# A change to a kernel

A Trainium2 kernel in Tile. Each change is traced through the code before it is run; then its result is given, and at the end why.

## The inputs

From the reference program:

~~~python
D_MODEL = 1024
BATCH = 1
SEQ = 256
DEPTH = 2
CHUNK = 64
Q_BLOCK = 128
MEM_LEN = 256
A_HEADS = 8
A_HEAD_DIM = 64
A_LEFT_CHUNKS = 8
A_BAND = (A_LEFT_CHUNKS + 1) * CHUNK
A_REL_MIN = -(CHUNK - 1)
A_REL_MAX = 256
A_REL_SIZE = A_REL_MAX - A_REL_MIN + 1
B_HEADS = 8
B_Q_LORA = 384
B_KV_LORA = 256
B_NOPE = 64
B_ROPE = 32
B_V = 64
ROPE_BASE = 10000.0
C_HEADS = 8
C_HEAD_DIM = 64
N_BRANCHES = 3
BRANCH_WIDTH = 512
A_COLS = 3 * A_HEADS * A_HEAD_DIM
B_COLS = B_Q_LORA + B_KV_LORA + B_ROPE
C_COLS = 3 * C_HEADS * C_HEAD_DIM
GATE_COLS = N_BRANCHES * D_MODEL
IN_COLS = A_COLS + B_COLS + C_COLS + C_HEADS + GATE_COLS
XA_HEADS = 4
XA_HEAD_DIM = 128
FFN_HIDDEN = ((8 * D_MODEL // 3 + 255) // 256) * 256
LN_EPS = 1e-5
RMS_EPS = 1e-6
kernel_name = "hybrid_chunk_causal_gated_encoder"
~~~

The reference program's inputs, by name, type and shape:

~~~text
x: float32 [1, 256, 1024]
mem: float32 [1, 256, 1024]
positions: int32 [1, 256]
ln_mix_g: float32 [2, 1024]
ln_mix_b: float32 [2, 1024]
w_in: float32 [2, 1024, 6824]
b_gate: float32 [2, 3, 1024]
b_forget: float32 [2, 8]
a_rel_bias: float32 [2, 8, 320]
b_q_norm: float32 [2, 384]
b_kv_norm: float32 [2, 256]
b_w_uq: float32 [2, 384, 768]
b_w_ukv: float32 [2, 256, 1024]
w_branch: float32 [2, 3, 512, 1024]
w_mix_out: float32 [2, 1024, 1024]
ln_xa_g: float32 [2, 1024]
ln_xa_b: float32 [2, 1024]
xa_w_q: float32 [2, 1024, 512]
xa_w_kv: float32 [2, 1024, 1024]
xa_w_o: float32 [2, 512, 1024]
ln_ffn_g: float32 [2, 1024]
ln_ffn_b: float32 [2, 1024]
ffn_w_gu: float32 [2, 1024, 5632]
ffn_w_down: float32 [2, 2816, 1024]
~~~

## The kernel

This version passes the check below. Parts that the changes do not touch are left out, as marked.

~~~python
import math
from contextlib import ExitStack
import concourse.bass as bass
import concourse.tile as tile
from concourse import mybir
from concourse.masks import make_identity
from concourse._compat import with_exitstack
F32 = mybir.dt.float32
F32R = mybir.dt.float32r
I32 = mybir.dt.int32
AF = mybir.ActivationFunctionType
ALU = mybir.AluOpType
AX = mybir.AxisListType
P = 128
L = 2
D = 1024
T = 256
KT = D // P
H = 8
DH = 64
REL = 320
QL = 384
KVL = 256
NOPE = 64
ROPE = 32
QD = NOPE + ROPE
XH = 4
FF = 2816
FT = FF // P
MAGIC = 12582912.0
NEG = -1.0e30
PRIO = 400
ALPHA = (2 * L) ** 0.25
LN_EPS = 1e-5
RMS_EPS = 1e-6
C_A = 0
C_CQ = 1536
C_CKV = C_CQ + QL
C_KR = C_CKV + KVL
C_C = C_KR + ROPE
C_F = C_C + 1536
C_G = C_F + H
class Chunks:
    def __init__(self, nc, raw_pool, split_pool, slot_pool, ahead_load, ahead_split):
        self.nc, self.raw_pool, self.split_pool, self.slot_pool = nc, raw_pool, split_pool, slot_pool
        self.plan, self.raw, self.parts = [], {}, {}
        self.loaded = self.split = self.used = 0
        self.ahead_load, self.ahead_split = ahead_load, ahead_split
    def add(self, kts, cols, pieces, slots=None):
        self.plan.append((kts, cols, pieces, slots))
    def _load(self, i):
        kts, cols, pieces, _ = self.plan[i]
        t = self.raw_pool.tile([P, kts, cols], F32, tag="raw", name=f"raw{i}")
        at = 0
        for src in pieces:
            w = src.shape[1]
            src = src.rearrange("(k p) n -> p k n", p=P)
            for k in range(0, kts, 2 if i < 2 else kts):
                e = k + (2 if i < 2 else kts)
                self.nc.sync.dma_start(t[:, k:e, at : at + w], src[:, k:e, :])
            at += w
        self.raw[i] = t
    def _split(self, i):
        kts, cols, _, slots = self.plan[i]
        raw = self.raw.pop(i)
        pool, tags = (self.split_pool, ("hi", "lo")) if slots is None else (self.slot_pool, slots)
        hi = pool.tile([P, kts, cols], F32R, tag=tags[0], name=f"hi{i}")
        lo = pool.tile([P, kts, cols], F32R, tag=tags[1], name=f"lo{i}")
        for h in range(2):
            c = (slice(None), slice(None), slice(h * cols // 2, (h + 1) * cols // 2))
            if kts % 2 == 0:
                c = (slice(None), slice(h * kts // 2, (h + 1) * kts // 2))
            self.nc.scalar.copy(hi[c], raw[c])
            self.nc.vector.tensor_tensor(
                out=lo[c], in0=raw[c], in1=hi[c].bitcast(F32), op=ALU.subtract
            )
        self.parts[i] = (hi, lo)
    def prefetch(self):
        n = len(self.plan)
        while self.loaded < min(n, self.used + self.ahead_load):
            self._load(self.loaded)
            self.loaded += 1
        while self.split < min(n, self.used + self.ahead_split, self.loaded):
            self._split(self.split)
            self.split += 1
    def next(self):
        i = self.used
        self.used += 1
        self.prefetch()
        while self.split <= i:
            if self.loaded <= self.split:
                self._load(self.loaded)
                self.loaded += 1
            self._split(self.split)
            self.split += 1
        return self.parts.pop(i)
@with_exitstack
def encoder_kernel(
# ... lines 99 to 103 left out
):
    nc = tc.nc
    mm = nc.tensor.matmul
    pool = lambda name, bufs, **kw: ctx.enter_context(tc.tile_pool(name=name, bufs=bufs, **kw))
    const = pool("const", 1)
    resid = pool("resid", 1)
    big = pool("big", 1)
    tmp = pool("tmp", 3)
    vals = pool("vals", 2)
    med = pool("med", 2)
    bcast = pool("bcast", 1)
    probs = pool("probs", 3)
    small = pool("small", 4)
    gate = pool("gate", 2)
    rawp = pool("rawp", 3)
    splitp = pool("splitp", 3)
    dram = pool("dram", 2, space=bass.MemoryType.DRAM)
    ps_mm = pool("ps_mm", 4, space=bass.MemoryType.PSUM)
    ps_at = pool("ps_at", 4, space=bass.MemoryType.PSUM)
    def bank(name):
        return ps_mm.tile([P, 512], F32, tag="mm", name=name)
    def abank(name):
        return ps_at.tile([P, 512], F32, tag="at", name=name)
    def bigtile(slot, name, dt=F32):
        return big.tile([P, 8, T], dt, tag=f"s{slot}", name=name)
    W = Chunks(nc, rawp, splitp, big, 5, 2)
# ... lines 130 to 170 left out
    for t in range(2):
        xt = resid.tile([P, D], F32, tag=f"x{t}", name=f"x{t}")
        for h in range(2):
            c = slice(512 * h, 512 * (h + 1))
            nc.sync.dma_start(xt[:, c], x_in[0, t * P : (t + 1) * P, c])
        x.append(xt)
        if t == 0:
            ident = const.tile([P, P], F32, tag="ident", name="ident")
            make_identity(nc, ident)
            W.ahead_load = 1
            W.prefetch()
    W.ahead_load = 5
    W.prefetch()
    nhalf = const.tile([P, 2], F32, tag="nhalf", name="nhalf")
    nc.gpsimd.memset(nhalf, -0.5)
    mask_b = const.tile([P, 384], F32, tag="mask_b", name="mask_b")
    nc.gpsimd.memset(mask_b, 0.0)
    nc.gpsimd.memset(mask_b[0:64, 64:128], NEG)
    nc.gpsimd.memset(mask_b[0:64, 320:384], NEG)
    tri = const.tile([P, T], F32, tag="tri", name="tri")
    nc.gpsimd.memset(tri, 1.0)
# ... lines 192 to 195 left out
    cc = const.tile([P, 2, ROPE], F32, tag="cc", name="cc")
    ss = const.tile([P, 2, ROPE], F32, tag="ss", name="ss")
    def rotary_tables():
        half = ROPE // 2
        pos_i = const.tile([P, 2], I32, tag="pos_i", name="pos_i")
        nc.sync.dma_start(pos_i, positions)
        pos = const.tile([P, 2], F32, tag="pos", name="pos")
        nc.vector.tensor_copy(pos, pos_i)
        freq = const.tile([P, half], F32, tag="freq", name="freq")
        for i in range(half):
            nc.gpsimd.memset(freq[:, i : i + 1], 10000.0 ** (-i / half))
        halfpi = const.tile([P, 1], F32, tag="halfpi", name="halfpi")
        nc.gpsimd.memset(halfpi, math.pi / 2)
        ang = const.tile([P, 2, half], F32, tag="ang", name="ang")
        for t in range(2):
            nc.vector.tensor_scalar(
                out=ang[:, t], in0=freq, scalar1=pos[:, t : t + 1], scalar2=None, op0=ALU.mult
            )
        n = const.tile([P, 2, half], F32, tag="turn", name="turn")
        nh = const.tile([P, 2, half], F32, tag="turn_h", name="turn_h")
        nc.vector.tensor_scalar(
            out=n, in0=ang, scalar1=1.0 / (2 * math.pi), scalar2=MAGIC, op0=ALU.mult, op1=ALU.add
        )
        nc.vector.tensor_scalar(out=n, in0=n, scalar1=MAGIC, scalar2=None, op0=ALU.subtract)
        nc.vector.tensor_scalar(
            out=nh, in0=n, scalar1=1.0 / 4096, scalar2=MAGIC, op0=ALU.mult, op1=ALU.add
        )
        nc.vector.tensor_scalar(
            out=nh, in0=nh, scalar1=MAGIC, scalar2=4096.0, op0=ALU.subtract, op1=ALU.mult
        )
        nc.vector.tensor_tensor(out=n, in0=n, in1=nh, op=ALU.subtract)
        c1 = 6.28125
        c2 = round((2 * math.pi - c1) * 2**20) / 2**20
        c3 = 2 * math.pi - c1 - c2
        for c in (c1, c2, c3):
            for part in (nh, n):
                nc.vector.scalar_tensor_tensor(
                    out=ang, in0=part, scalar=-c, in1=ang, op0=ALU.mult, op1=ALU.add
                )
        lim = 3.1415925
        nc.vector.tensor_scalar(
            out=ang, in0=ang, scalar1=lim, scalar2=-lim, op0=ALU.min, op1=ALU.max
        )
        nc.scalar.activation(ss[:, :, half:], ang, AF.Sin)
        nc.vector.scalar_tensor_tensor(
            out=n, in0=ang, scalar=-1.0, in1=ang, op0=ALU.mult, op1=ALU.max
        )
        nc.scalar.activation(cc[:, :, 0:half], n, AF.Sin, bias=halfpi, scale=-1.0)
        nc.vector.tensor_copy(cc[:, :, half:], cc[:, :, 0:half])
        nc.vector.tensor_scalar(
            out=ss[:, :, 0:half], in0=ss[:, :, half:], scalar1=-1.0, scalar2=None, op0=ALU.mult
        )
    xTh = const.tile([P, KT, T], F32R, tag="xTh", name="xTh")
    xTl = const.tile([P, KT, T], F32R, tag="xTl", name="xTl")
    def split_out(hi, lo, ps):
        nc.scalar.copy(hi, ps)
        nc.vector.tensor_tensor(out=lo, in0=ps, in1=hi.bitcast(F32), op=ALU.subtract)
    def transpose_in(src, hi, lo, t, name):
        with tc.high_priority(PRIO):
            transpose_in_(src, hi, lo, t, name)
    def transpose_in_(src, hi, lo, t, name):
        for g in range(2):
            ps = abank(f"{name}_t{t}{g}")
            for k in range(4):
                nc.tensor.transpose(
                    ps[:, k * P : (k + 1) * P], src[:, (4 * g + k) * P : (4 * g + k + 1) * P], ident
                )
            split_out(
                hi[:, 4 * g : 4 * g + 4, t * P : (t + 1) * P],
                lo[:, 4 * g : 4 * g + 4, t * P : (t + 1) * P],
                ps.rearrange("p (k q) -> p k q", k=4),
            )
    def ws(ps, w, m, k0, act, kts, start=True, stop=True):
        hi, lo = w
        ah, al = act
        for k in range(kts):
            c = slice(m * P, (m + 1) * P)
            mm(ps, hi[:, k, c], ah[:, k0 + k, :], start=start and k == 0, stop=False)
            mm(ps, hi[:, k, c], al[:, k0 + k, :], start=False, stop=False)
            mm(ps, lo[:, k, c], ah[:, k0 + k, :], start=False, stop=stop and k == kts - 1)
    def as_(ps, w, c, k0, act, t, kts, start=True, stop=True):
        hi, lo = w
        ah, al = act
        s = slice(t * P, (t + 1) * P)
        for k in range(kts):
            mm(ps, ah[:, k0 + k, s], hi[:, k, c], start=start and k == 0, stop=False)
            mm(ps, ah[:, k0 + k, s], lo[:, k, c], start=False, stop=False)
            mm(ps, al[:, k0 + k, s], hi[:, k, c], start=False, stop=stop and k == kts - 1)
    def rstd(dst, src, scale, eps):
        nc.gpsimd.tensor_scalar(
            out=dst, in0=src, scalar1=scale, scalar2=eps, op0=ALU.mult, op1=ALU.add
        )
        nc.gpsimd.tensor_tensor(out=dst, in0=dst, in1=nhalf[:, 0 : dst.shape[1]], op=ALU.pow)
    def load_gains(g, b, name):
        gt = med.tile([P, D], F32, tag="med", name=f"{name}_g")
        bt = med.tile([P, D], F32, tag="med", name=f"{name}_b")
        nc.sync.dma_start(gt, g.partition_broadcast(P))
        nc.sync.dma_start(bt, b.partition_broadcast(P))
        return gt, bt
    def norm_residual(t, ps, gb, name, last=False):
        with tc.high_priority(PRIO):
            norm_residual_(t, ps, gb, name, last)
    def norm_residual_(t, ps, gb, name, last):
        g, b = gb
        xt = x[t]
        st = small.tile([P, 2, 6], F32, tag="st", name=f"{name}_st{t}")
# ... lines 302 to 307 left out
        mv = small.tile([P, 2], F32, tag="mv", name=f"{name}_mv{t}")
        nc.vector.bn_aggr(mv, st.rearrange("p a b -> p (a b)"))
        r = small.tile([P, 1], F32, tag="r", name=f"{name}_r{t}")
# ... lines 311 to 324 left out
    xT = (xTh, xTl)
    def softmax_head(name, s, bias0, bias1, scale):
        p = probs.tile([P, 512], F32, tag="p", name=f"{name}_p")
        nm = small.tile([P, 2], F32, tag="nm", name=f"{name}_nm")
        sm = small.tile([P, 2], F32, tag="sm", name=f"{name}_sm")
        for i, (c, bias) in enumerate(((slice(0, 128), bias0), (slice(128, 384), bias1))):
            nc.vector.tensor_tensor_reduce(
                out=p[:, c], in0=s[:, c], in1=bias, scale=-scale, scalar=3.0e38,
                op0=ALU.add, op1=ALU.min, accum_out=nm[:, i : i + 1],
            )
            nc.scalar.activation(
                p[:, c], p[:, c], AF.Exp, bias=nm[:, i : i + 1], scale=-1.0,
                accum_out=sm[:, i : i + 1],
            )
        nc.vector.reciprocal(sm, sm)
        for i, c in enumerate((slice(0, 128), slice(128, 384))):
            nc.vector.tensor_scalar(
                out=p[:, c], in0=p[:, c], scalar1=sm[:, i : i + 1], scalar2=None, op0=ALU.mult
            )
        return p
    class Heads:
        def __init__(self, name, q, k, v, bias, scale, y):
            self.name, self.q, self.k, self.v, self.bias = name, q, k, v, bias
            self.scale, self.y, self.h, self.o, self.p = scale, y, 0, None, None
        def step(self):
            h = self.h
            if h > H:
                return False
            self.h += 1
            nm = f"{self.name}{h}"
            pt = None
            if h > 0:
                ps = abank(f"{nm}_ptps")
                for i in range(3):
                    c = slice(i * P, (i + 1) * P)
                    nc.tensor.transpose(ps[:, c], self.p[:, c], ident)
                pt = probs.tile([P, 512], F32, tag="pt", name=f"{nm}_pt", bufs=2)
                nc.vector.tensor_copy(pt[:, 0:384], ps[:, 0:384])
            if h < H:
                q, k = self.q(h), self.k(h)
                s = abank(f"{nm}_s")
                mm(s[:, 0:128], q[:, 0:128], k[:, 0:128], start=True, stop=True)
                mm(s[:, 128:384], q[:, 128:256], k, start=True, stop=True)
                b0, b1 = self.bias(h)
                self.p = softmax_head(nm, s, b0, b1, self.scale)
            if h > 0:
                h -= 1
                if h % 2 == 0:
                    self.o = abank(f"{nm}_o")
                rows = slice(64 * (h % 2), 64 * (h % 2) + 64)
                c = slice(h * DH, (h + 1) * DH)
                mm(self.o[rows, 0:256], self.v[0][:, c], pt[:, 0:256], start=True, stop=False)
                mm(self.o[rows, 128:256], self.v[1][:, c], pt[:, 256:384], start=False, stop=True)
                if h % 2 == 1:
                    split_out(self.y[:, h // 2, :], self.y[:, 4 + h // 2, :], self.o[:, 0:256])
            return True
    pending = []
    def heads(n):
        while n and pending:
            if pending[0].step():
                n -= 1
            else:
                pending.pop(0)
    def flush(hd):
        while hd.h <= H:
            heads(1)
    def mixer(l, finish):
        name = f"l{l}"
        qg = bcast.tile([P, QL + KVL], F32, tag="qg", name=name + "qg")
        nc.sync.dma_start(qg[:, 0:QL], b_q_norm[l].partition_broadcast(P))
        nc.sync.dma_start(qg[:, QL:], b_kv_norm[l].partition_broadcast(P))
        bf = bcast.tile([P, H], F32, tag="bf", name=name + "bf")
        nc.sync.dma_start(bf, b_forget[l].partition_broadcast(P))
        hb = bcast.tile([P, 24], F32, tag="hb", name=name + "hb")
        nc.sync.dma_start(hb, b_gate[l])
        nc.vector.tensor_scalar(out=hb, in0=hb, scalar1=0.5, scalar2=None, op0=ALU.mult)
        rel = bigtile(1, name + "rel")
        nc.gpsimd.memset(rel[0:64, :, 0:64], NEG)
# ... lines 403 to 427 left out
        cns, kpe, logf = [], [], small.tile([P, 2, H], F32, tag="logf", name=name + "logf")
        z = small.tile([P, 2, H], F32, tag="z", name=name + "z")
        e = small.tile([P, 2, H], F32, tag="e", name=name + "e")
        for t in range(2):
            cn = tmp.tile([P, 768], F32, tag="tmp", name=f"{name}cn{t}")
            sq = small.tile([P, 2], F32, tag="sq", name=f"{name}sq{t}")
            rs = small.tile([P, 2], F32, tag="rs", name=f"{name}rs{t}")
# ... lines 435 to 443 left out
            kp = small.tile([P, ROPE], F32, tag="kp", name=f"{name}kp{t}")
            kq = small.tile([P, ROPE], F32, tag="kq", name=f"{name}kq{t}")
# ... lines 446 to 457 left out
        nc.scalar.activation(e, e, AF.Ln, bias=1.0)
# ... lines 459 to 475 left out
        fq = small.tile([P, 2, H], F32, tag="fq", name=name + "fq")
        fk = bigtile(4, name + "fk")
        def forget_sums():
            fq_ps = abank(name + "fq")
            mm(fq_ps[:, 0:8], tri[:, 0:128], logf[:, 0, :], start=True, stop=True)
            mm(fq_ps[:, 8:16], tri[:, 128:256], logf[:, 0, :], start=True, stop=False)
            mm(fq_ps[:, 8:16], tri[:, 0:128], logf[:, 1, :], start=False, stop=True)
            nc.vector.tensor_copy(fq.rearrange("p a b -> p (a b)"), fq_ps[:, 0:16])
            fr_ps = abank(name + "fr")
            mm(fr_ps[0:8, 0:256], logf[:, 0, :], tri, start=True, stop=False)
            mm(fr_ps[0:8, 128:256], logf[:, 1, :], tri[:, 0:128], start=False, stop=True)
            fr = gate.tile([H, T], F32, tag="fb", name=name + "fr")
            nc.vector.tensor_scalar(
                out=fr, in0=fr_ps[0:8, 0:256], scalar1=-1.0, scalar2=None, op0=ALU.mult
            )
            fd = dram.tile([H, T], F32, tag="fd", name=name + "fd")
            nc.sync.dma_start(fd, fr)
            nc.sync.dma_start(
                fk.rearrange("p a b -> p (a b)"), fd.rearrange("a b -> (a b)").partition_broadcast(P)
            )
        def qk_pairs(dst, tag):
            for c in range(4):
                w = W.next()
                ps = bank(f"{name}{tag}{c}")
                for m in range(2):
                    ws(ps[:, m * T : (m + 1) * T], w, m, 0, xT, 8)
                nc.scalar.mul(
                    dst[:, 2 * c : 2 * c + 2, :], ps.rearrange("p (m q) -> p m q", m=2),
                    DH**-0.5 if c < 2 else 1.0,
                )
                yield
        def values(tag):
            w0, w1 = W.next(), W.next()
            v = vals.tile([P, 2, 512], F32, tag="v", name=f"{name}{tag}")
            for t in range(2):
                ps = bank(f"{name}{tag}{t}")
                as_(ps, w0, slice(0, 512), 0, xT, t, 4, True, False)
                as_(ps, w1, slice(0, 512), 4, xT, t, 4, False, True)
                nc.scalar.copy(v[:, t, :], ps)
            return [v[:, 0, :], v[:, 1, :]]
        qka = bigtile(0, name + "qka")
        for c, _ in enumerate(qk_pairs(qka, "a")):
            if c == 3:
                latents_in()
        va = values("va")
        ya, yb, yc = (bigtile(i, name + "y" + s, F32R) for i, s in ((7, "a"), (8, "b"), (3, "c")))
        def pair(t, off):
            return lambda h: t[64 * (h % 2) : 64 * (h % 2) + 64, off + h // 2, :]
        ha = Heads(
            name + "a", pair(qka, 0), pair(qka, 4), va,
            lambda h: (rel[:, h, 127::-1], rel[:, h, ::-1]), 1.0, ya,
        )
        pending.append(ha)
        heads(1)
        forget_sums()
        def heads_in(src, dst, tag):
            for hp in range(4):
                ps = abank(f"{name}{tag}bT{hp}")
                for i in range(2):
                    for t in range(2):
                        nc.tensor.transpose(
                            ps[0:QD, (2 * i + t) * P : (2 * i + t + 1) * P],
                            src[t][:, 2 * hp + i, :], ident,
                        )
                nc.scalar.copy(
                    dst[0:QD, 2 * hp : 2 * hp + 2, :], ps[0:QD].rearrange("p (m q) -> p m q", m=2)
                )
        qb, kb = bigtile(5, name + "qb"), bigtile(6, name + "kb")
        qtok = [tmp.tile([P, H, QD], F32, tag="tmp", name=f"{name}qt{t}") for t in range(2)]
        for c in range(2):
            w = W.next()
            for t in range(2):
# ... lines 548 to 552 left out
                ra = small.tile([P, 4, ROPE], F32, tag="ra", name=f"{name}ra{c}{t}", bufs=2)
                rb = small.tile([P, 4, ROPE], F32, tag="rb", name=f"{name}rb{c}{t}", bufs=2)
                bc = lambda z: z.unsqueeze(1).broadcast_to([P, 4, z.shape[1]])
                nc.vector.tensor_tensor(
                    out=ra, in0=v[:, :, NOPE:QD], in1=bc(cc[:, t]), op=ALU.mult
                )
                nc.vector.tensor_tensor(
                    out=rb[:, :, 0:16], in0=v[:, :, NOPE + 16 : QD], in1=bc(ss[:, t, 0:16]), op=ALU.mult
                )
                nc.vector.tensor_tensor(
                    out=rb[:, :, 16:32], in0=v[:, :, NOPE : NOPE + 16], in1=bc(ss[:, t, 16:32]), op=ALU.mult
                )
                nc.vector.tensor_tensor(out=qtok[t][:, hs, NOPE:QD], in0=ra, in1=rb, op=ALU.add)
            heads(1)
        w = W.next()
        vb = vals.tile([P, 2, 512], F32, tag="v", name=f"{name}vb")
        ktok = [tmp.tile([P, H, QD], F32, tag="tmp", name=f"{name}kt{t}") for t in range(2)]
        for t in range(2):
            for c in range(2):
                ps = bank(f"{name}ukv{c}{t}")
                as_(ps, w, slice(512 * c, 512 * (c + 1)), 0, (cTh[:, 3:5], cTl[:, 3:5]), t, 2)
                v = ps.rearrange("p (h d) -> p h d", h=4)
                hs = slice(4 * c, 4 * c + 4)
                nc.scalar.copy(ktok[t][:, hs, 0:NOPE], v[:, :, 0:NOPE])
                nc.vector.tensor_copy(
                    vb[:, t, 256 * c : 256 * (c + 1)].rearrange("p (h d) -> p h d", h=4),
                    v[:, :, NOPE:128],
                )
            nc.gpsimd.tensor_copy(
                ktok[t][:, :, NOPE:QD], kpe[t].unsqueeze(1).broadcast_to([P, H, ROPE])
            )
        heads_in(qtok, qb, "q")
        heads(1)
        qkc = bigtile(2, name + "qkc")
        for c, _ in enumerate(qk_pairs(qkc, "c")):
            heads(1)
            if c == 0:
                heads_in(ktok, kb, "k")
        flush(ha)
        vc = values("vc")
        def forget_bias(h):
            fb = gate.tile([P, 512], F32, tag="fb", name=f"{name}fb{h}")
            nc.gpsimd.tensor_scalar(
                out=fb[:, 0:128], in0=fk[:, h, 0:128], scalar1=fq[:, 0, h : h + 1], scalar2=None,
                op0=ALU.add,
            )
            nc.gpsimd.tensor_scalar(
                out=fb[:, 128:384], in0=fk[:, h, :], scalar1=fq[:, 1, h : h + 1], scalar2=None,
                op0=ALU.add,
            )
            diag = fb.rearrange("p (a b) -> p a b", a=2)[:, :, 0:128]
            nc.gpsimd.affine_select(
                out=diag, in_=diag, pattern=[[0, 2], [-1, 128]], compare_op=ALU.is_ge,
                fill=NEG, base=0, channel_multiplier=1,
            )
            return fb[:, 0:128], fb[:, 128:384]
        hbr = Heads(
            name + "b", lambda h: qb[0:QD, h, :], lambda h: kb[0:QD, h, :], [vb[:, 0, :], vb[:, 1, :]],
            lambda h: (mask_b[:, 0:128], mask_b[:, 128:384]), QD**-0.5, yb,
        )
        hc = Heads(name + "c", pair(qkc, 0), pair(qkc, 4), vc, forget_bias, 1.0, yc)
        pending.extend([hbr, hc])
        acc = bigtile(0, name + "acc")
        mh, ml = bigtile(5, name + "mh", F32R), bigtile(6, name + "ml", F32R)
        for n, (hd, y) in enumerate(((ha, ya), (hbr, yb), (hc, yc))):
            flush(hd)
            for c in range(4):
                if n == 2 and c == 1:
                    memory_in(l)
                w = W.next()
                gps = bank(f"{name}g{n}{c}")
                for m in range(2):
                    ws(gps[:, m * T : (m + 1) * T], w, m, 0, xT, 8)
                    if m == 0:
                        heads(1)
                th = gate.tile([P, 2, T], F32, tag="th", name=f"{name}th{n}{c}")
                for m in range(2):
                    col = n * 8 + 2 * c + m
                    nc.scalar.activation(
                        th[:, m, :], gps[:, m * T : (m + 1) * T], AF.Tanh,
                        bias=hb[:, col : col + 1], scale=0.5,
                    )
                if c % 2 == 0:
                    wb = W.next()
                pps = bank(f"{name}p{n}{c}")
                for m in range(2):
                    ws(pps[:, m * T : (m + 1) * T], wb, 2 * (c % 2) + m, 0, (y[:, 0:4], y[:, 4:8]), 4)
                    if m == 0:
                        heads(1)
                v = pps.rearrange("p (m q) -> p m q", m=2)
                a = acc[:, 2 * c : 2 * c + 2, :]
                dst = a if n == 0 else th
                nc.vector.scalar_tensor_tensor(
                    out=dst, in0=th, scalar=1.0, in1=v, op0=ALU.add, op1=ALU.mult
# ... lines 647 to 657 left out
        return out_proj(4, (mh, ml), 2, gb, name + "mix")
    def out_proj(chunks, act, kts, gb, name, last=False, tail=2, inside=False):
        ps = [[bank(f"{name}o{t}{h}") for h in range(2)] for t in range(2)]
        def part(w, i, t, h):
            a = act(i) if callable(act) else (act[0][:, kts * i :], act[1][:, kts * i :])
            as_(
                ps[t][h], w, slice(512 * h, 512 * (h + 1)), 0, a, t, kts,
                i == 0, i == chunks - 1,
            )
        def finish(t):
            if not last:
                transpose_in(x[t], xTh, xTl, t, name)
        for i in range(chunks - tail):
            w = W.next()
            for t in range(2):
                for h in range(2):
                    part(w, i, t, h)
        rest = [W.next() for _ in range(tail)]
        for t in range(2):
            for h in range(2):
                for j, w in enumerate(rest):
                    if inside and (t, h, j) == (1, 1, tail - 1):
                        finish(0)
                    part(w, chunks - tail + j, t, h)
            norm_residual(t, ps[t], gb, name, last)
        return finish
    memory = {}
    def memory_in(l):
        name = f"x{l}"
        memh, meml = bigtile(1, name + "memh", F32R), bigtile(8, name + "meml", F32R)
        mt = big.tile([P, 2, D], F32, tag="s4", name=name + "mem")
        nc.sync.dma_start(mt, mem[0].rearrange("(t p) d -> p t d", p=P))
        for t in range(2):
            transpose_in(mt[:, t], memh, meml, t, name + "m")
        memory[l] = (memh, meml)
    def cross(l, finish):
        name = f"x{l}"
        gb = load_gains(ln_xa_g[l], ln_xa_b[l], name)
        memT = memory[l]
        qk = bigtile(2, name + "qk")
        def project(i, act, scale, after=()):
            for c in range(2):
                w = W.next()
                ps = bank(f"{name}qk{i}{c}")
                for m in range(2):
                    ws(ps[:, m * T : (m + 1) * T], w, m, 0, act, 8)
                    if (c, m) in after:
                        after[c, m]()
                nc.scalar.mul(
                    qk[:, 4 * i + 2 * c : 4 * i + 2 * c + 2, :],
                    ps.rearrange("p (m q) -> p m q", m=2), scale,
                )
        project(1, memT, 1.0, {(0, 1): lambda: finish(0), (1, 0): lambda: finish(1)})
        project(0, xT, P**-0.5)
        p = bigtile(7, name + "p")
        for h in range(XH):
            s = abank(f"{name}s{h}")
            for t in range(2):
                mm(
                    s[:, t * T : (t + 1) * T], qk[:, h, t * P : (t + 1) * P], qk[:, 4 + h, :],
                    start=True, stop=True,
                )
            nm = small.tile([P, 2], F32, tag="nm", name=f"{name}nm{h}")
            sm = small.tile([P, 2], F32, tag="sm", name=f"{name}sm{h}")
            nc.vector.tensor_reduce(
                out=nm, in_=s.rearrange("p (t k) -> p t k", t=2), axis=AX.X, op=ALU.max, negate=True
            )
            for t in range(2):
# ... lines 726 to 730 left out
            for t in range(2):
                nc.vector.tensor_scalar(
                    out=p[:, 2 * h + t, :], in0=p[:, 2 * h + t, :], scalar1=sm[:, t : t + 1],
                    scalar2=None, op0=ALU.mult,
                )
        pt = bigtile(0, name + "pt").rearrange("p (t a) (b q) -> p t (a b) q", t=2, q=P)
        o = bigtile(3, name + "o", F32R)
        def probs_in(t):
            for hp in range(2):
                ps = abank(f"{name}pp{t}{hp}")
                for i in range(2):
                    for k in range(2):
                        nc.tensor.transpose(
                            ps[:, (2 * i + k) * P : (2 * i + k + 1) * P],
                            p[:, 2 * (2 * hp + i) + t, k * P : (k + 1) * P], ident,
                        )
                nc.vector.tensor_copy(
                    pt[:, t, 4 * hp : 4 * hp + 4, :], ps.rearrange("p (a q) -> p a q", a=4)
                )
        def values_in(t):
            ps = abank(f"{name}o{t}")
            for h in range(XH):
                for k in range(2):
                    mm(
                        ps[:, h * P : (h + 1) * P], v[:, k, h * P : (h + 1) * P],
                        pt[:, t, 2 * h + k, :], start=k == 0, stop=k == 1,
                    )
            s = slice(t * P, (t + 1) * P)
            split_out(o[:, 0:4, s], o[:, 4:8, s], ps.rearrange("p (h q) -> p h q", h=4))
        w0, w1 = W.next(), W.next()
        v = vals.tile([P, 2, 512], F32, tag="v", name=f"{name}v")
        for t in range(2):
            ps = bank(f"{name}v{t}")
            as_(ps, w0, slice(0, 512), 0, memT, t, 4, True, False)
            as_(ps, w1, slice(0, 512), 4, memT, t, 4, False, True)
            nc.scalar.copy(v[:, t, :], ps)
            if t == 0:
                probs_in(0)
        values_in(0)
        probs_in(1)
        ww = [W.next() for _ in range(2)]
        for t in range(2):
            pso = [bank(f"{name}xo{t}{h}") for h in range(2)]
            for j, w in enumerate(ww):
                for h in range(2):
                    as_(
                        pso[h], w, slice(512 * h, 512 * (h + 1)), 0,
                        (o[:, 2 * j : 4], o[:, 4 + 2 * j : 8]), t, 2, j == 0, j == 1,
                    )
            norm_residual(t, pso, gb, name)
            if t == 0:
                values_in(1)
        return lambda t: transpose_in(x[t], xTh, xTl, t, name)
    def ffn(l, finish):
        name = f"f{l}"
        gb = load_gains(ln_ffn_g[l], ln_ffn_b[l], name)
        hh, hl = [], []
        def hidden(c, n, src, t=None):
            i, k = divmod(2 * c, 8)
            if i == len(hh):
                hh.append(bigtile((0, 2, 3)[i], f"{name}hh{i}", F32R))
                hl.append(bigtile((5, 6, 7)[i], f"{name}hl{i}", F32R))
            s = slice(0, T) if t is None else slice(t * P, (t + 1) * P)
            split_out(hh[i][:, k : k + n, s], hl[i][:, k : k + n, s], src)
        FIRST = 2
        finish(0)
        first = []
        for t in range(2):
            gu = [bank(f"{name}gu{t}{c}") for c in range(FIRST)]
            for c in range(FIRST):
                for i in range(2):
                    if t == 0:
                        first.append(W.next())
                    as_(gu[c][:, i * 256 : (i + 1) * 256], first[2 * c + i], slice(0, 256), 0, xT, t, 8)
                    if t == 0 and (c, i) == (1, 0):
                        finish(1)
            h = probs.tile([P, 512], F32, tag="p", name=f"{name}ht{t}")
            for c in range(FIRST):
                a = slice(256 * c, 256 * (c + 1))
                nc.scalar.activation(h[:, a], gu[c][:, 0:256], AF.Silu)
                nc.vector.tensor_tensor(out=h[:, a], in0=h[:, a], in1=gu[c][:, 256:512], op=ALU.mult)
            ps = abank(f"{name}hT{t}")
            for k in range(4):
                nc.tensor.transpose(ps[:, k * P : (k + 1) * P], h[:, k * P : (k + 1) * P], ident)
            hidden(0, 4, ps.rearrange("p (k q) -> p k q", k=4), t)
        for c in range(FIRST, FT // 2):
            g, u = bank(f"{name}g{c}"), bank(f"{name}u{c}")
            for ps in (g, u):
                w = W.next()
                for m in range(2):
                    ws(ps[:, m * T : (m + 1) * T], w, m, 0, xT, 8)
            sg = gate.tile([P, 2, T], F32, tag="th", name=f"{name}sg{c}")
            nc.scalar.activation(sg.rearrange("p m q -> p (m q)"), g, AF.Silu)
            nc.vector.tensor_tensor(
                out=sg.rearrange("p m q -> p (m q)"), in0=sg.rearrange("p m q -> p (m q)"), in1=u,
                op=ALU.mult,
            )
            hidden(c, 2, sg)
        def act(i):
            j, k = divmod(2 * i, 8)
            return hh[j][:, k : k + 2], hl[j][:, k : k + 2]
        return out_proj(FT // 2, act, 2, gb, name, last=l == L - 1, tail=3, inside=True)
    finish = lambda t: transpose_in(x[t], xTh, xTl, t, "x0")
    rotary_tables()
    for l in range(L):
        finish = mixer(l, finish)
        finish = cross(l, finish)
        finish = ffn(l, finish)
_INS = [
    "x", "mem", "positions", "ln_mix_g", "ln_mix_b", "w_in", "b_gate", "b_forget", "a_rel_bias",
# ... lines 841 to 843 left out
def kernel(**inputs):
    import numpy as np
    import concourse.bacc as bacc
    from concourse.bass_utils import run_bass_kernel_spmd
    nc = bacc.Bacc("TRN2", target_bir_lowering=False, num_devices=1, dynamic_dma_scratch_size=1024)
    arrays, args = {}, []
    for name in _INS:
# ... lines 851 to 857 left out
        args.append(
            nc.dram_tensor(f"in_{name}", a.shape, mybir.dt.from_np(a.dtype), kind="ExternalInput").ap()
        )
    o = nc.dram_tensor("out_0", (1, T, D), F32, kind="ExternalOutput").ap()
# ... lines 862 to 866 left out
~~~

## The check

Each version is built for the chip and then run in the instruction-level simulator with its race detector on. The run must end, and the outputs must be finite and agree with the reference within bounds. A version can fail by a data race, a semaphore race, a deadlock, NaN or inf, wrong values, a read of memory that it has not written, or a refusal by the build. The simulator fills memory that was never written with NaN and refuses most reads of bytes that still belong to an earlier tile. Tile gives a tile its slot at its first write; tiles of one tag take their slots in the order in which the code first writes them, while other ready work may be reordered; a deadlock over slots is found when the kernel is built. The race detector takes semaphore waits and drains, with what follows from them, as order. Queue order serves between TensorE's matmuls and transposes, except in the row-tile case below; on another engine it does not order a compute instruction's write after an earlier compute instruction's read, whatever the distance. It also counts as data races, when nothing orders them, two engines on one PSUM bank and 32-partition quadrant, reads included; two matmuls from different row tiles of one tiling mode into one bank and quadrant; and two Pool instructions in which different Q7 cores both read or both write the same 16 partitions, the cores being counted from each operand's start partition. A wait on an engine's compute instruction covers its earlier compute instructions. Most reads of SBUF or PSUM bytes last written under another tensor's name are refused, padding included.

## Change 1, to the kernel above

~~~diff
--- before.py
+++ after.py
@@ -75,11 +75,14 @@
                 out=lo[c], in0=raw[c], in1=hi[c].bitcast(F32), op=ALU.subtract
             )
         self.parts[i] = (hi, lo)
-    def prefetch(self):
+    def load_ahead(self):
         n = len(self.plan)
         while self.loaded < min(n, self.used + self.ahead_load):
             self._load(self.loaded)
             self.loaded += 1
+    def prefetch(self):
+        n = len(self.plan)
+        self.load_ahead()
         while self.split < min(n, self.used + self.ahead_split, self.loaded):
             self._split(self.split)
             self.split += 1
@@ -109,10 +112,10 @@
     resid = pool("resid", 1)
     big = pool("big", 1)
     tmp = pool("tmp", 3)
-    vals = pool("vals", 2)
+    vals = pool("vals", 3)
     med = pool("med", 2)
     bcast = pool("bcast", 1)
-    probs = pool("probs", 3)
+    probs = pool("probs", 2)
     small = pool("small", 4)
     gate = pool("gate", 2)
     rawp = pool("rawp", 3)
@@ -178,9 +181,10 @@
             ident = const.tile([P, P], F32, tag="ident", name="ident")
             make_identity(nc, ident)
             W.ahead_load = 1
-            W.prefetch()
+            W.load_ahead()
+    W.ahead_load = 3
+    W.load_ahead()
     W.ahead_load = 5
-    W.prefetch()
     nhalf = const.tile([P, 2], F32, tag="nhalf", name="nhalf")
     nc.gpsimd.memset(nhalf, -0.5)
     mask_b = const.tile([P, 384], F32, tag="mask_b", name="mask_b")
@@ -265,7 +269,7 @@
                 lo[:, 4 * g : 4 * g + 4, t * P : (t + 1) * P],
                 ps.rearrange("p (k q) -> p k q", k=4),
             )
-    def ws(ps, w, m, k0, act, kts, start=True, stop=True):
+    def ws(ps, w, m, k0, act, kts, start=True, stop=True, at=None):
         hi, lo = w
         ah, al = act
         for k in range(kts):
@@ -273,7 +277,9 @@
             mm(ps, hi[:, k, c], ah[:, k0 + k, :], start=start and k == 0, stop=False)
             mm(ps, hi[:, k, c], al[:, k0 + k, :], start=False, stop=False)
             mm(ps, lo[:, k, c], ah[:, k0 + k, :], start=False, stop=stop and k == kts - 1)
-    def as_(ps, w, c, k0, act, t, kts, start=True, stop=True):
+            if at and k == at[0]:
+                at[1]()
+    def as_(ps, w, c, k0, act, t, kts, start=True, stop=True, at=None):
         hi, lo = w
         ah, al = act
         s = slice(t * P, (t + 1) * P)
@@ -281,6 +287,8 @@
             mm(ps, ah[:, k0 + k, s], hi[:, k, c], start=start and k == 0, stop=False)
             mm(ps, ah[:, k0 + k, s], lo[:, k, c], start=False, stop=False)
             mm(ps, al[:, k0 + k, s], hi[:, k, c], start=False, stop=stop and k == kts - 1)
+            if at and k == at[0]:
+                at[1]()
     def rstd(dst, src, scale, eps):
         nc.gpsimd.tensor_scalar(
             out=dst, in0=src, scalar1=scale, scalar2=eps, op0=ALU.mult, op1=ALU.add
@@ -345,49 +353,51 @@
     class Heads:
         def __init__(self, name, q, k, v, bias, scale, y):
             self.name, self.q, self.k, self.v, self.bias = name, q, k, v, bias
-            self.scale, self.y, self.h, self.o, self.p = scale, y, 0, None, None
-        def step(self):
-            h = self.h
-            if h > H:
-                return False
-            self.h += 1
+            self.scale, self.y, self.done = scale, y, 0
+        def scores(self, h):
             nm = f"{self.name}{h}"
-            pt = None
-            if h > 0:
-                ps = abank(f"{nm}_ptps")
-                for i in range(3):
-                    c = slice(i * P, (i + 1) * P)
-                    nc.tensor.transpose(ps[:, c], self.p[:, c], ident)
-                pt = probs.tile([P, 512], F32, tag="pt", name=f"{nm}_pt", bufs=2)
-                nc.vector.tensor_copy(pt[:, 0:384], ps[:, 0:384])
-            if h < H:
-                q, k = self.q(h), self.k(h)
-                s = abank(f"{nm}_s")
-                mm(s[:, 0:128], q[:, 0:128], k[:, 0:128], start=True, stop=True)
-                mm(s[:, 128:384], q[:, 128:256], k, start=True, stop=True)
-                b0, b1 = self.bias(h)
-                self.p = softmax_head(nm, s, b0, b1, self.scale)
-            if h > 0:
-                h -= 1
-                if h % 2 == 0:
-                    self.o = abank(f"{nm}_o")
-                rows = slice(64 * (h % 2), 64 * (h % 2) + 64)
-                c = slice(h * DH, (h + 1) * DH)
-                mm(self.o[rows, 0:256], self.v[0][:, c], pt[:, 0:256], start=True, stop=False)
-                mm(self.o[rows, 128:256], self.v[1][:, c], pt[:, 256:384], start=False, stop=True)
-                if h % 2 == 1:
-                    split_out(self.y[:, h // 2, :], self.y[:, 4 + h // 2, :], self.o[:, 0:256])
-            return True
-    pending = []
-    def heads(n):
-        while n and pending:
-            if pending[0].step():
-                n -= 1
-            else:
-                pending.pop(0)
+            q, k = self.q(h), self.k(h)
+            s = abank(f"{nm}_s")
+            mm(s[:, 0:128], q[:, 0:128], k[:, 0:128], start=True, stop=True)
+            mm(s[:, 128:384], q[:, 128:256], k, start=True, stop=True)
+            b0, b1 = self.bias(h)
+            self.p = softmax_head(nm, s, b0, b1, self.scale)
+        def turn(self, h):
+            nm = f"{self.name}{h}"
+            ps = abank(f"{nm}_ptps")
+            for i in range(3):
+                c = slice(i * P, (i + 1) * P)
+                nc.tensor.transpose(ps[:, c], self.p[:, c], ident)
+            self.pt = probs.tile([P, 384], F32, tag="pt", name=f"{nm}_pt")
+            nc.vector.tensor_copy(self.pt, ps[:, 0:384])
+        def values(self, h):
+            if h % 2 == 0:
+                self.o = abank(f"{self.name}{h}_o")
+            rows = slice(64 * (h % 2), 64 * (h % 2) + 64)
+            c = slice(h * DH, (h + 1) * DH)
+            pt = self.pt
+            mm(self.o[rows, 0:256], self.v[0][:, c], pt[:, 0:256], start=True, stop=False)
+            mm(self.o[rows, 128:256], self.v[1][:, c], pt[:, 256:384], start=False, stop=True)
+            if h % 2 == 1:
+                split_out(self.y[:, h // 2, :], self.y[:, 4 + h // 2, :], self.o[:, 0:256])
+            self.done += 1
+    line, stage = [], [0]
+    def step():
+        i = stage[0]
+        if i == len(line) + 2:
+            return
+        stage[0] += 1
+        for stg, back in ((Heads.values, 2), (Heads.turn, 1), (Heads.scores, 0)):
+            if 0 <= i - back < len(line):
+                stg(*line[i - back])
     def flush(hd):
-        while hd.h <= H:
-            heads(1)
+        while hd.done < H:
+            step()
+    def queue(hd):
+        if stage[0] == len(line) + 2:
+            line.clear()
+            stage[0] = 0
+        line.extend((hd, h) for h in range(H))
     def mixer(l, finish):
         name = f"l{l}"
         qg = bcast.tile([P, QL + KVL], F32, tag="qg", name=name + "qg")
@@ -504,7 +514,7 @@
                     DH**-0.5 if c < 2 else 1.0,
                 )
                 yield
-        def values(tag):
+        def values(tag, after=()):
             w0, w1 = W.next(), W.next()
             v = vals.tile([P, 2, 512], F32, tag="v", name=f"{name}{tag}")
             for t in range(2):
@@ -512,6 +522,8 @@
                 as_(ps, w0, slice(0, 512), 0, xT, t, 4, True, False)
                 as_(ps, w1, slice(0, 512), 4, xT, t, 4, False, True)
                 nc.scalar.copy(v[:, t, :], ps)
+                if after:
+                    after[t]()
             return [v[:, 0, :], v[:, 1, :]]
         qka = bigtile(0, name + "qka")
         for c, _ in enumerate(qk_pairs(qka, "a")):
@@ -525,8 +537,8 @@
             name + "a", pair(qka, 0), pair(qka, 4), va,
             lambda h: (rel[:, h, 127::-1], rel[:, h, ::-1]), 1.0, ya,
         )
-        pending.append(ha)
-        heads(1)
+        queue(ha)
+        step()
         forget_sums()
         def heads_in(src, dst, tag):
             for hp in range(4):
@@ -563,7 +575,7 @@
                     out=rb[:, :, 16:32], in0=v[:, :, NOPE : NOPE + 16], in1=bc(ss[:, t, 16:32]), op=ALU.mult
                 )
                 nc.vector.tensor_tensor(out=qtok[t][:, hs, NOPE:QD], in0=ra, in1=rb, op=ALU.add)
-            heads(1)
+            step()
         w = W.next()
         vb = vals.tile([P, 2, 512], F32, tag="v", name=f"{name}vb")
         ktok = [tmp.tile([P, H, QD], F32, tag="tmp", name=f"{name}kt{t}") for t in range(2)]
@@ -582,16 +594,20 @@
                 ktok[t][:, :, NOPE:QD], kpe[t].unsqueeze(1).broadcast_to([P, H, ROPE])
             )
         heads_in(qtok, qb, "q")
-        heads(1)
+        step()
+        hbr = Heads(
+            name + "b", lambda h: qb[0:QD, h, :], lambda h: kb[0:QD, h, :], [vb[:, 0, :], vb[:, 1, :]],
+            lambda h: (mask_b[:, 0:128], mask_b[:, 128:384]), QD**-0.5, yb,
+        )
+        queue(hbr)
         qkc = bigtile(2, name + "qkc")
         for c, _ in enumerate(qk_pairs(qkc, "c")):
-            heads(1)
+            step()
             if c == 0:
                 heads_in(ktok, kb, "k")
-        flush(ha)
-        vc = values("vc")
+        vc = values("vc", (step, step))
         def forget_bias(h):
-            fb = gate.tile([P, 512], F32, tag="fb", name=f"{name}fb{h}")
+            fb = gate.tile([P, 384], F32, tag="fb", name=f"{name}fb{h}")
             nc.gpsimd.tensor_scalar(
                 out=fb[:, 0:128], in0=fk[:, h, 0:128], scalar1=fq[:, 0, h : h + 1], scalar2=None,
                 op0=ALU.add,
@@ -600,18 +616,14 @@
                 out=fb[:, 128:384], in0=fk[:, h, :], scalar1=fq[:, 1, h : h + 1], scalar2=None,
                 op0=ALU.add,
             )
-            diag = fb.rearrange("p (a b) -> p a b", a=2)[:, :, 0:128]
+            diag = fb.rearrange("p (a b) -> p a b", a=3)[:, 0::2, :]
             nc.gpsimd.affine_select(
                 out=diag, in_=diag, pattern=[[0, 2], [-1, 128]], compare_op=ALU.is_ge,
                 fill=NEG, base=0, channel_multiplier=1,
             )
             return fb[:, 0:128], fb[:, 128:384]
-        hbr = Heads(
-            name + "b", lambda h: qb[0:QD, h, :], lambda h: kb[0:QD, h, :], [vb[:, 0, :], vb[:, 1, :]],
-            lambda h: (mask_b[:, 0:128], mask_b[:, 128:384]), QD**-0.5, yb,
-        )
         hc = Heads(name + "c", pair(qkc, 0), pair(qkc, 4), vc, forget_bias, 1.0, yc)
-        pending.extend([hbr, hc])
+        queue(hc)
         acc = bigtile(0, name + "acc")
         mh, ml = bigtile(5, name + "mh", F32R), bigtile(6, name + "ml", F32R)
         for n, (hd, y) in enumerate(((ha, ya), (hbr, yb), (hc, yc))):
@@ -624,7 +636,7 @@
                 for m in range(2):
                     ws(gps[:, m * T : (m + 1) * T], w, m, 0, xT, 8)
                     if m == 0:
-                        heads(1)
+                        step()
                 th = gate.tile([P, 2, T], F32, tag="th", name=f"{name}th{n}{c}")
                 for m in range(2):
                     col = n * 8 + 2 * c + m
@@ -638,7 +650,7 @@
                 for m in range(2):
                     ws(pps[:, m * T : (m + 1) * T], wb, 2 * (c % 2) + m, 0, (y[:, 0:4], y[:, 4:8]), 4)
                     if m == 0:
-                        heads(1)
+                        step()
                 v = pps.rearrange("p (m q) -> p m q", m=2)
                 a = acc[:, 2 * c : 2 * c + 2, :]
                 dst = a if n == 0 else th
@@ -695,19 +707,17 @@
         gb = load_gains(ln_xa_g[l], ln_xa_b[l], name)
         memT = memory[l]
         qk = bigtile(2, name + "qk")
-        def project(i, act, scale, after=()):
+        def project(i, act, scale, after={}):
             for c in range(2):
                 w = W.next()
                 ps = bank(f"{name}qk{i}{c}")
                 for m in range(2):
-                    ws(ps[:, m * T : (m + 1) * T], w, m, 0, act, 8)
-                    if (c, m) in after:
-                        after[c, m]()
+                    ws(ps[:, m * T : (m + 1) * T], w, m, 0, act, 8, at=after.get((c, m)))
                 nc.scalar.mul(
                     qk[:, 4 * i + 2 * c : 4 * i + 2 * c + 2, :],
                     ps.rearrange("p (m q) -> p m q", m=2), scale,
                 )
-        project(1, memT, 1.0, {(0, 1): lambda: finish(0), (1, 0): lambda: finish(1)})
+        project(1, memT, 1.0, {(0, 1): (7, lambda: finish(0)), (1, 1): (2, lambda: finish(1))})
         project(0, xT, P**-0.5)
         p = bigtile(7, name + "p")
         for h in range(XH):
@@ -747,16 +757,20 @@
                 nc.vector.tensor_copy(
                     pt[:, t, 4 * hp : 4 * hp + 4, :], ps.rearrange("p (a q) -> p a q", a=4)
                 )
-        def values_in(t):
-            ps = abank(f"{name}o{t}")
-            for h in range(XH):
+        def values_in(t, hp):
+            ps = abank(f"{name}o{t}{hp}")
+            for i in range(2):
+                h = 2 * hp + i
                 for k in range(2):
                     mm(
-                        ps[:, h * P : (h + 1) * P], v[:, k, h * P : (h + 1) * P],
+                        ps[:, i * P : (i + 1) * P], v[:, k, h * P : (h + 1) * P],
                         pt[:, t, 2 * h + k, :], start=k == 0, stop=k == 1,
                     )
             s = slice(t * P, (t + 1) * P)
-            split_out(o[:, 0:4, s], o[:, 4:8, s], ps.rearrange("p (h q) -> p h q", h=4))
+            split_out(
+                o[:, 2 * hp : 2 * hp + 2, s], o[:, 4 + 2 * hp : 6 + 2 * hp, s],
+                ps[:, 0 : 2 * P].rearrange("p (h q) -> p h q", h=2),
+            )
         w0, w1 = W.next(), W.next()
         v = vals.tile([P, 2, 512], F32, tag="v", name=f"{name}v")
         for t in range(2):
@@ -766,7 +780,8 @@
             nc.scalar.copy(v[:, t, :], ps)
             if t == 0:
                 probs_in(0)
-        values_in(0)
+        values_in(0, 0)
+        values_in(0, 1)
         probs_in(1)
         ww = [W.next() for _ in range(2)]
         for t in range(2):
@@ -777,9 +792,9 @@
                         pso[h], w, slice(512 * h, 512 * (h + 1)), 0,
                         (o[:, 2 * j : 4], o[:, 4 + 2 * j : 8]), t, 2, j == 0, j == 1,
                     )
+                if t == 0:
+                    values_in(1, j)
             norm_residual(t, pso, gb, name)
-            if t == 0:
-                values_in(1)
         return lambda t: transpose_in(x[t], xTh, xTl, t, name)
     def ffn(l, finish):
         name = f"f{l}"
@@ -801,9 +816,10 @@
                 for i in range(2):
                     if t == 0:
                         first.append(W.next())
-                    as_(gu[c][:, i * 256 : (i + 1) * 256], first[2 * c + i], slice(0, 256), 0, xT, t, 8)
-                    if t == 0 and (c, i) == (1, 0):
-                        finish(1)
+                    as_(
+                        gu[c][:, i * 256 : (i + 1) * 256], first[2 * c + i], slice(0, 256), 0, xT, t, 8,
+                        at=(2, lambda: finish(1)) if (t, c, i) == (0, 1, 1) else None,
+                    )
             h = probs.tile([P, 512], F32, tag="p", name=f"{name}ht{t}")
             for c in range(FIRST):
                 a = slice(256 * c, 256 * (c + 1))
@@ -830,7 +846,7 @@
             j, k = divmod(2 * i, 8)
             return hh[j][:, k : k + 2], hl[j][:, k : k + 2]
         return out_proj(FT // 2, act, 2, gb, name, last=l == L - 1, tail=3, inside=True)
-    finish = lambda t: transpose_in(x[t], xTh, xTl, t, "x0")
+    finish = lambda t: transpose_in_(x[t], xTh, xTl, t, "x0")
     rotary_tables()
     for l in range(L):
         finish = mixer(l, finish)
~~~

### Trace

1. Hunks in order.
- `Chunks`: `load_ahead` is split out of `prefetch`; touches rawp tag "raw".
- Pools: `vals` 2 to 3, `probs` 3 to 2.
- Start-up: loads only (1, then 3 chunks), no split; `ahead_load` ends at 5.
- `ws`/`as_`: optional hook `at` after trip `k`.
- `Heads`: three stages run over a shared `line`; "pt" is 384 wide with the pool's 2 slots; tags "p", "pt", "at".
- `values(tag, after)`: a step after each `t`.
- `hbr` queued before `qkc`; `flush(ha)` removed; fb 512 to 384 wide, with a new `diag` view.
- `cross`: hooks in `project`; `values_in` per head pair, one bank each, second half placed between out-projection parts.
- `ffn`: `finish(1)` moved into the fourth group. The first `finish` drops its priority.

2. Loading. Are there ever more raw tiles waiting than slots allow? Start-up loads chunks 0, 1, 2 into three slots. The first `next()` sets `used` to 1, loads 3, 4, 5 and splits 0, 1, 2. Loads 3 to 5 take the slots of raw 0 to 2, whose readers are those splits. The splits need hi/lo slots only: three for a default chunk. No split needs a later raw, so there is no cycle. After that first call `loaded` is 6 and `split` is 3, which is what the old code reached. The plan itself is left out.

3. Space. `vals` grows by 2*512*4 = 4096 bytes. "p" loses one slot of 2048. "pt" goes from 2*2048 to 2*1536, minus 1024. "fb" goes from 2*2048 to 2*1536, minus 1024. The sum is 4096 - 4096 = 0, so the total stays where it was. `fr` needs 1024 bytes and fits 1536.

4. Step schedule, layer 0. `queue(ha)` makes `line` 8 long. i=0 follows `queue`; i=1,2 in the query loop; i=3 after `heads_in(qtok...)`. Then `hbr` makes it 16. The qkc loop gives i=4..7; `values("vc")` gives i=8 and 9. At i=8: values a6, turn a7, scores b0. At i=9: values a7, turn b0, scores b1. `ha.done` is 8, so `flush(ha)` at n=0 issues nothing. `hc` extends to 24. n=0 gives i=10..17, and i=17 runs values b7, turn c0, scores c1; `hbr.done` is 8. n=1 gives i=18..25, and i=25 runs values c7 (index 23). `stage` is 26 = 24+2, so n=2 steps return, and the next layer's `queue` clears the line. No head is skipped or doubled.

5. Are operands ready at the first use? Scores b0 at i=8 read `qb` (before i=3) and `kb`, written by `heads_in(ktok, kb, "k")` after i=4. Values b0 at i=10 reads `vb`, filled earlier. Scores c0 at i=16 read `qkc` and `fk`, both earlier; values c0 at i=18 reads `vc`. `ya` is complete at i=9 and first read in n=0. `yb` is complete at i=17, the last step of n=0, before n=1; `yc` at i=25 before n=2.

6. Does `self.p` or `self.pt` get overwritten too soon? In a step, values reads the pt of index i-2, then turn replaces it with that of i-1; turn reads p of i-1 before scores assigns a new one. At i=8 turn a7 uses `ha.p` while scores b0 sets `hbr.p`, separate attributes. Two "p" slots: p of index i takes the slot of index i-2, whose last reader was the transposes of step i-1. Two "pt" slots: pt of i-1 takes that of i-3, read by values in step i-1. Both releases come earlier in code order.

7. `vals`: va is read by values a6 and a7 after vc's first copy, so three values are live (va, vb, vc). Three slots hold them; cross's `v` takes va's, released after i=9. Two slots would have jammed; the third resolves it.

8. "at" banks. Does `o`, held between an even and an odd head, block anything? After i=2, values a0 holds `o` while `heads_in(qtok...)` takes four more tiles; after i=4, a2 does likewise around the ktok call. That leaves three slots for tiles which each close after one scalar copy. Even if one had to reuse o's slot, `o` closes by values a1 or a3, which needs the `pt` already turned in the previous step and no new bank. Those matmuls are not first writes under the tag, so they may run ahead. No cycle.

9. PSUM accumulation in `o`. Even heads write partitions 0-63, odd 64-127. The Trainium skill's PSUM page says a first matmul clears its bank only on the quadrants written, so the odd head's start leaves quadrants 0 and 1 alone. Contraction is 128 rows in both, so no different row tiles meet in one bank. Scores with K=64 at partition 0 or 64 each have their own `s` tile.

10. `big` slots. Is a chunk split into a slot still read? qka and rel last serve scores a7 at i=7, before vc, as in the old order. qb/kb end at i=15 and qkc/fk at i=23, earlier than before. yb is first written one call earlier (i=11, n=0 c=0 during pps); yc similarly at i=19. A `wb` placed in those tags would be read after that write in the old order too (c=1 pps against c=1 gps). The chunk slot list is left out. `memory_in` at n=2 reuses s1, s8, s4 after rel, yb and fk are finished.

11. `diag`: 384 columns as three 128-blocks, `0::2` picks 0 and 2: columns 0:128 and 256:384. The old view, two 256-blocks cut to 128, gave the same columns. The shape [P, 2, 128] fits `pattern`. Pool reads and writes SBUF only, with all operands starting at partition 0, so each core stays on its own 16 partitions. `fb` columns are all written by the two tensor_scalars. pt is copied whole, and nothing unwritten is read.

12. Hooks. `after.get((c, m))` is None or a pair; `at[1]()` takes no argument. In `project(1, memT...)`, finish(1) after k=2 of (1,1) interleaves transposes into "at" banks with an open group in an "mm" bank; the zero region is per bank, so the partial sum stays. xT is first read by `project(0, xT...)`, later. In `ffn`, the fourth t=0 group reads columns 0:128 of xT, while `finish(1)` writes 128:256; t=1 reads follow.

13. `values_in(t, hp)`: head h=2hp+i writes bank columns i*128; each group closes before the next start, so clearing bits costs nothing. `split_out` writes hi 2hp..2hp+1 and lo 4+2hp..5+2hp, four blocks of each over hp=0,1. `pt[:, t, 2h+k]` matches `4*hp + 2i + k` from `probs_in`. For t=1, probs_in(1) is earlier, and values_in(1,0) and (1,1) both precede the t=1 projection. t=0 reads only its own columns of `o`.

14. Dropping priority on the first transposes changes only scheduling preference; data edges remain. norm_residual_ and latents_in are partly unseen and unchanged by the diff.

15. Weighing: no fault was followed to an end. The riskiest new access is values a6/a7 reading va after vc has begun, closed by `vals = pool("vals", 3)`; next is `o` held across `heads_in`, closed by values needing no new bank. The forecast is that the version will pass, with remaining doubt in the unseen slot list.

Verdict before the run: it passes the check (chance of passing: 84 in 100).

### Result

The version passed the check.

## Why change 1 passed

A near version deadlocked:

~~~text
DeadlockException: Deadlock detected!
Tile f0_g_3652 (needed by I-3654, InstDMACopy from kernel.py::300) is waiting for a slot of tag 'med' of pool 'med' (bufs=2); all of that tag's slots are held by x0_b_3124, x0_g_3123.
Tile l1rel_5421 (needed by I-5422, InstMemset from kernel.py::408) is waiting for a slot of tag 's1' of pool 'big' (bufs=1); all of that tag's slots are held by hi49_3544.
Tile x0o_3434 (needed by I-3521, InstTensorCopy from kernel.py::255) is waiting for a slot of tag 's3' of pool 'big' (bufs=1); all of that tag's slots are held by l0yc_739.
[cut]
~~~

From that version to this one:

~~~diff
--- before.py
+++ after.py
@@ -385,4 +385,6 @@
     def step():
         i = stage[0]
+        if i == len(line) + 2:
+            return
         stage[0] += 1
         for stg, back in ((Heads.values, 2), (Heads.turn, 1), (Heads.scores, 0)):
@@ -393,5 +395,7 @@
             step()
     def queue(hd):
-        stage[0] = min(stage[0], len(line)) if line else 0
+        if stage[0] == len(line) + 2:
+            line.clear()
+            stage[0] = 0
         line.extend((hd, h) for h in range(H))
     def mixer(l, finish):
~~~

The easiest place to break was the change of layer in the shared `line`. Layer 0 gives 24 entries, and the step at i=25 finishes the last head. The n=2 loop still calls `step()` eight times. Here `if i == len(line) + 2: return` holds `stage[0]` at 26, and layer 1's `queue(ha)` sees 26 = 24 + 2, clears the line and starts at 0.

The near version lacks both pieces. Its counter runs on to 34, and `min(stage[0], len(line))` sets it back to 24 on a line never cleared. Layer 1's first step then repeats `values` for layer 0's c6 and `turn` for c7. Its second repeats `values` for c7, whose `split_out` writes layer 0's `yc` again.

So `l0yc_739` keeps an accessor in layer 1 and cannot leave slot `s3`, which `x0o_3434` needs earlier, in layer 0's cross. That is the line "all of that tag's slots are held by l0yc_739". The waits on `med` and `s1` are likely consequences, and the list is cut. The deciding rule, that a slot is freed only after its tile's last access, comes from Tile and the message. The build found the cycle, so no program resulted.

On a chip. No chip run of this version is shown, and a pass in the simulator leaves that open.

The trace in hindsight. Step 4 decided it: its recount, i=0 to 25 and "`stage` is 26 = 24+2, so n=2 steps return, and the next layer's `queue` clears the line", is exactly what the near version lacked. Step 15 ranked other places as riskiest and did not name this one.

Step 7's "Two slots would have jammed" is a guess, not run: a6 and a7 do not depend on vc, so ready work might free va's slot. Step 10 rested partly on the left-out slot list, step 14 on code only partly printed. The pass settles for the build that the `big` and `at` slots do not deadlock.

To carry over. When work from several stages or layers shares one queue with a running index, count the calls past its end and the index at the next refill. An entry repeated there touches old tiles and keeps their slots from later ones.
